# A change to a kernel

A Trainium2 kernel in raw Bass. Each change is traced through the code before it is run; then its result is given, and at the end why.

## The inputs

From the reference program:

~~~python
D_MODEL = 1024
BATCH = 1
SEQ = 256
DEPTH = 2
MEM_LEN = 256
EPS = 1e-6
N_EVEN = (DEPTH + 1) // 2
N_ODD = DEPTH // 2
MLSTM_HEADS = 4
MLSTM_DQK = 64
MLSTM_DV = 128
MLSTM_CHUNK = 64
GATE_SOFTCAP = 15.0
SB_HEADS = 4
SB_DH = 128
SB_BLOCK = 128
GDN_HEADS = 8
GDN_DK = 128
GDN_DV = 128
GDN_CONV = 4
GDN_CHUNK = 64
XA_HEADS = 4
XA_DH = D_MODEL // XA_HEADS
D_FF = 4 * D_MODEL
ML_QK = MLSTM_HEADS * MLSTM_DQK
ML_V = MLSTM_HEADS * MLSTM_DV
SB_W = SB_HEADS * SB_DH
AB_SIZES = (ML_QK, ML_QK, ML_V, ML_V, MLSTM_HEADS, MLSTM_HEADS, SB_W, SB_W, SB_W)
AB_IN = sum(AB_SIZES)
AB_OUT = ML_V + SB_W
GDN_QK = GDN_HEADS * GDN_DK
GDN_VW = GDN_HEADS * GDN_DV
GDN_CONV_CH = 2 * GDN_QK + GDN_VW
C_SIZES = (GDN_CONV_CH, GDN_VW, GDN_HEADS, GDN_HEADS)
C_IN = sum(C_SIZES)
N_MIXERS = 2
N_POOL_LAYERS = (DEPTH + 1) // 2
N_ATTN_LAYERS = DEPTH // 2
POOL_WINDOWS = (2, 4, 8, 16)
N_POOL_GROUPS = len(POOL_WINDOWS)
POOL_GC = D_MODEL // N_POOL_GROUPS
HEAD_DIM = 64
N_KV_HEADS = 4
def setup_inputs(seed=0):
    out = dict(first_inputs(seed))
    for name, value in second_inputs(seed + 1).items():
        if name != "x":
            out[name + "_2"] = value
    return out
def setup_inputs(seed=0):
    import zlib
    import numpy as np
    out = dict(_drawn_inputs(seed))
    spreads = {}
    factors = {'ab_b_i': 8.0,
     'ab_head_gain': 5.332,
     'c_head_gain': 7.505,
     'xa_norm': 8.0,
     'mem_norm': 8.0,
     'pool_b_2': 2.81,
     'attn_b_qkv_2': 4.14,
     'ffn_conv_b_2': 3.289}
    for name, (base, spread) in spreads.items():
        noise = np.random.default_rng([zlib.crc32(name.encode()), seed]).standard_normal(out[name].shape)
        drawn = base * np.exp(spread * noise) if base else spread * noise
        out[name] = jnp.asarray(drawn.astype(out[name].dtype))
    for name, factor in factors.items():
        out[name] = (out[name] * factor).astype(out[name].dtype)
    return out
~~~

## The kernel

This version passes the check below. Parts that the changes do not touch are left out, as marked.

~~~python
import math
import numpy as np
import concourse.bass as bass
from concourse import mybir
from contextlib import ExitStack
F32 = mybir.dt.float32
F32R = mybir.dt.float32r
ACT = mybir.ActivationFunctionType
ALU = mybir.AluOpType
AX = mybir.AxisListType
ds = bass.ds
P = 128
T = 256
TT = T // P
D = 1024
KT = D // P
RING = 4
NEG = -1e30
EPS = 1e-6
LEVELS = 7
WINDOWS = (2, 4, 8, 16)
SWA_HEADS = 16
FF = 4096
# ... lines 24 to 29 stand in the diff
def shape_constants():
    i, j = np.arange(P)[:, None], np.arange(P)[None, :]
    parts = {}
    parts["ident"] = i == j
    parts["ones"] = np.ones((P, P))
    parts["suffix"] = i >= j
    parts["causal_min"] = np.concatenate([np.where(i <= j, 0, NEG), np.zeros((P, P))], 1)
    parts["causal_add"] = np.where(i <= j, 0, NEG)
    parts["strict"] = i < j
    parts["strict_min"] = np.where(i < j, 0, NEG)
    for b in range(LEVELS):
        parts[f"level{b}"] = ((i >> (b + 1)) == (j >> (b + 1))) & (((i >> b) & 1) == 0) & (((j >> b) & 1) == 1)
    for h in range(8):
        parts[f"select{h}"] = np.repeat(i == h, P, 1)
    parts["unit_col"] = np.repeat(np.arange(79)[None, :] == 39, P, 0)
    s, t = np.arange(T)[:, None], np.arange(T)[None, :]
    for w in WINDOWS:
# ... lines 47 to 54 stand in the diff
        arrays.append(v.astype(np.float32))
        n += v.shape[1]
    return np.ascontiguousarray(np.concatenate(arrays, 1)), at
CONST, CONST_AT = shape_constants()
VECTORS = [
    [("mem_norm", 0, 8), ("mix_norm", 0, 16), ("xa_norm", 0, 16), ("mlp_norm", 0, 16), ("norm_mix_2", 0, 16),
# ... lines 61 to 67 left out
STREAM = [("memkv", 32), ("ab_in", 24), ("ab_o", 8), ("xq0", 8), ("xo0", 8), ("mlp0", 64),
          ("gdn_in", 32), ("gdn_o", 8), ("xq1", 8), ("xo1", 8), ("mlp1", 64),
          ("pool", 2), ("ffn0", 66), ("qkv", 12), ("swa_o", 8), ("ffn1", 66)]
UNIT0, UNITS = {}, 0
for _name, _n in STREAM:
    UNIT0[_name] = UNITS
    UNITS += _n
TURNS = ["mem", "ab", "ab_o", "xq0", "xo0", "mlp0", "gdn", "gdn_o", "xq1", "xo1", "mlp1", "pool", "ffn0", "swa",
# ... lines 76 to 82 stand in the diff
EVACS = [("memkv", 8), ("ab_in", 6), ("xq0", 2), ("gdn_in", 8), ("xq1", 2), ("qkv", 3)]
EVAC0, _n = {}, 0
for _name, _k in EVACS:
    EVAC0[_name] = _n
    _n += _k
def root_at(name):
    n = 0
    for k, (who, signals, _, _) in enumerate(ROOTS):
        n += signals
        if who == name:
            return n, k
    raise KeyError(name)
class Order:
    def __init__(self, eng, sem):
        self.eng, self.sem, self.count, self.turn = eng, sem, 0, 0
    def __call__(self, ins):
        ins.then_inc(self.sem, 1)
        self.count += 1
        self.eng.wait_ge(self.sem, self.turn + self.count)
    def loop(self, i, per):
        self.turn, self.start, self.per = i * per, self.count, per
    def end(self, turns):
        assert self.count - self.start == self.per, (self.count - self.start, self.per)
        self.turn, self.count = 0, self.start + turns * self.per
def program(nc, a, out):
    ctx = ExitStack()
    with ctx:
# ... lines 110 to 113 left out
        def at(name, shape, word, dt=F32):
            n = int(np.prod(shape))
            assert word + n <= SLAB, (name, word + n)
            return nc.alloc_sbuf_tensor_at(name, [P] + list(shape), dt, offset=first + 4 * word)
# ... lines 118 to 121 left out
        PS = ctx.enter_context(nc.psum_tensor("PS", [P, 8, 512], F32))
        x = sb("x", [TT, D])
        xn_at = place[0]
        xn = sb("xn", [TT, D])
        xt_at = place[0]
# ... lines 127 to 135 left out
        ss = sb("ss", [16])
        var = sb("var", [16])
        rstd = sb("rstd", [16])
        inv_ms = sb("inv_ms", [2])
        neghalf = sb("neghalf", [16])
        eps_col = sb("eps_col", [1])
        gbias = sb("gbias", [8])
        ffn_gain = sb("ffn_gain", [2, KT])
        sinks = sb("sinks", [SWA_HEADS])
        vbias = sb("vbias", [256])
        K1 = sb("K1", [KT, T])
        V1 = sb("V1", [TT, D])
        arena_at = place[0]
        shared_at = SLAB - 4096
        K0 = at("K0", [KT, T], shared_at)
        V0 = at("V0", [TT, D], shared_at + 2048)
# ... lines 152 to 157 stand in the diff
                self.tag, self.word, self.end = tag, start, end
            def __call__(self, name, *shape):
                t = at(f"{self.tag}_{name}", list(shape), self.word)
                self.word += (int(np.prod(shape)) + 7) // 8 * 8
                assert self.word <= self.end, (name, self.word - self.end)
                return t
        A = Arena("start")
        vec_rows = A("vec_rows", len(VECTORS), P)
        A = Arena("ab")
        ab_qk = A("qk", 4, T)
        ab_v = A("v", TT, 4, 132)
        ab_og = A("og", TT, 512)
        sb_q, sb_k = A("sq", 4, T), A("sk", 4, T)
        sb_v = A("sv", TT, 512)
# ... lines 172 to 183 left out
        A = Arena("xa")
# ... lines 185 to 188 left out
        A = Arena("mlp", end=shared_at - 4096)
        relu = A("relu", 2, 4, T)
        relu2 = A("relu2", 2, 4, T)
        A = Arena("glu", end=shared_at - 4096)
# ... lines 193 to 196 left out
        A = Arena("gd", end=SLAB)
# ... lines 198 to 207 left out
        A = Arena("gdc", start=over, end=SLAB)
        gd_pad = A("pad", 2, 4, 264)
        gd_acc = A("acc", 2, 4, T)
        gd_sq = [at("gd_sqq", [8, T], over - 2048), at("gd_sqk", [8, T], over - 4096)]
        gd_rows = at("gd_rows", [8, T], xn_at)
        gd_Y = at("gd_Y", [2, 8, P], xt_at)
        gd_S = at("gd_S", [8, P], xt_at + 2048)
        gd_vn = at("gd_vn", [8, P], xt_at + 3072)
        gd_o = xn
        gd_osqt = at("gd_osqt", [2, D], over + 2048)
        A = Arena("gds", start=arena_at + 19472, end=SLAB)
        gd_cols = A("cols", 7, 8)
        gd_eg, gd_beg, gd_kdc, gd_gl = A("eg", 8), A("beg", 8), A("kdc", 8), A("gl", 8)
        gd_nea, gd_last = A("nea", 8), A("last", 8)
        A = Arena("swa")
# ... lines 223 to 229 stand in the diff
        sw_qb = A("qb", 8)
        def C(name):
            n, w = CONST_AT[name]
            return const[:, n:n + w]
# ... lines 234 to 241 left out
        def vec(name, k, i=0):
            b, n = vec_at(name, k)
            return cols[:, b, ds(n + i, 1)] if not isinstance(i, int) else cols[:, b, n + i:n + i + 1]
        ident, ones = C("ident"), C("ones")
# ... lines 246 to 248 left out
        def sem(name):
            return ctx.enter_context(nc.semaphore(name))
        raw_landed = [sem(f"raw_landed{s}") for s in range(RING)]
        hi_done, lo_done, w_used = sem("hi_done"), sem("lo_done"), sem("w_used")
        const_landed, vec_landed, x_landed = sem("const_landed"), sem("vec_landed"), sem("x_landed")
        mem_landed, misc_landed, bc_landed = sem("mem_landed"), sem("misc_landed"), sem("bc_landed")
# ... lines 255 to 261 stand in the diff
        glu_in, glu_conv, glu_silued, glu_mult = sem("glu_in"), sem("glu_conv"), sem("glu_silued"), sem("glu_mult")
        (ab_gates, ab_f, ab_lnf, ab_rows_done, ab_turned, ab_args, ab_decayed, ab_scores, ab_probs, ab_outs, ab_norm,
         ab_sq, ab_mixed) = [sem(f"ab_{n}_s") for n in (
             "gates", "f", "lnf", "rows", "turned", "args", "decayed", "scores", "probs", "outs", "norm", "sq", "mixed")]
        sb_z, sb_kept, sb_lned, sb_sped, sb_cum, sb_arg, sb_w, sb_out = [
            sem(f"sb_{n}_s") for n in ("z", "kept", "ln", "sp", "cum", "arg", "w", "out")]
        xa_scores, xa_max, xa_exp, xa_probs, xa_turned, xa_pt_act, xa_pt_dve = [
            sem(f"xa_{n}_s") for n in ("scores", "max", "exp", "probs", "turned", "pt_act", "pt_dve")]
        (gd_conv, gd_free, gd_gates_s, gd_f, gd_lnf, gd_rows_s, gd_sqd, gd_sums, gd_rooted, gd_logs, gd_colt,
         gd_colk, gd_exps, gd_bcast, gd_args, gd_decayed, gd_kk, gd_qk, gd_vt, gd_tok, gd_scaled, gd_made, gd_masked,
         gd_yps, gd_ysb, gd_xps, gd_xnew, gd_fin_pe, gd_fin_act, gd_fin_dve, gd_mixed, gd_osq_s) = [
             sem(f"gd_{n}_s") for n in (
# ... lines 274 to 281 stand in the diff
        def halves(v, size, which):
            return v.rearrange("p h (a w t) -> p h a w t", w=2, t=size)[:, :, :, which, :]
        block = ctx.enter_context(nc.Block())
# ... lines 285 to 288 left out
        def _(sp):
            def load(u, src, i=0, per=0, halves=False):
                slot, n, _ = slot_of(u, i, per)
                if u >= RING:
                    sp.wait_ge(lo_done, n - RING + 1)
                dst = w_raw[:, slot].rearrange("p k (h n) -> p (k h) n", h=2) if halves else w_raw[:, slot]
                sp.dma_start(dst, src).then_inc(raw_landed[slot], 16)
# ... lines 296 to 330 left out
            sp.dma_start(const[:, :], a["const"]).then_inc(const_landed, 16)
            sp.dma_start(xn[:, :, :], a["mem"][0].rearrange("(t p) n -> p t n", p=P)).then_inc(mem_landed, 16)
            for b, rows in enumerate(VECTORS):
                n = 0
                for who, r0, count in rows:
                    src = a[who]
                    if len(src.shape) == 3:
                        src = src.rearrange("a b c -> (a b c)")
                    elif len(src.shape) == 2:
                        src = src.rearrange("a b -> (a b)")
                    src = src.rearrange("(r c) -> r c", c=P)[r0:r0 + count, :]
                    sp.dma_start(vec_rows[n:n + count, b, :], src).then_inc(vec_landed, 16)
                    n += count
            load_chunk(0, a["xa_wk"][0], 0)
            sp.dma_start(x[:, :, :], a["x"][0].rearrange("(t p) n -> p t n", p=P)).then_inc(x_landed, 16)
            sp.wait_ge(gate_zeroed, 1)
            abg = a["ab_w_in"][0].rearrange("(k p) n -> p k n", p=P)
            cg = a["c_w_in"][0].rearrange("(k p) n -> p k n", p=P)
            with nc.allow_non_contiguous_dma("gate columns and per-partition values"):
                for dst, src in (
# ... lines 351 to 359 left out
                    sp.dma_start(dst, src).then_inc(misc_landed, 16)
# ... lines 361 to 368 left out
            def cross(l):
                load_square(UNIT0[f"xq{l}"], a["xa_wq"][l])
                load_square(UNIT0[f"xo{l}"], a["xa_wo"][l])
                if l == 1:
                    sp.wait_ge(x_updates, X_COUNT["xq1"])
                    for k, who in enumerate(("final_norm", "norm_f_2", "pool_b_2", "pool_scale_2")):
                        src = a[who]
                        if len(src.shape) == 3:
                            src = src.rearrange("a b c -> a (b c)")
                        elif len(src.shape) == 1:
                            src = src.rearrange("(a n) -> a n", a=1)
                        sp.dma_start(bc[:, k, :], src.broadcast_to([P, D])).then_inc(bc_landed, 16)
# ... lines 381 to 384 left out
            def pool():
                for k in range(2):
                    u = UNIT0["pool"] + k
                    sp.wait_ge(lo_done, u - RING + 1)
                    sp.dma_start(w_raw[:, u % RING].rearrange("p g (k n) -> p (g k) n", k=2),
                                 a["pool_w_2"][0, 2 * k:2 * k + 2].rearrange("g (k p) n -> p (g k) n", p=P))\
                        .then_inc(raw_landed[u % RING], 16)
            def swa():
                with sp.Fori(0, 3) as i:
# ... lines 394 to 399 left out
            cross(1)
            load_mlp(UNIT0["mlp1"], a["mlp_w1"][1], a["mlp_w2"][1])
            pool()
# ... lines 403 to 411 stand in the diff
            pool.memset(gate_w[:, :, :, :], 0.0).then_inc(gate_zeroed, 1)
            pool.memset(f32(zeros[:, :]), 0.0).then_inc(pool_set, 1)
# ... lines 414 to 425 stand in the diff
            root("ab")
            root("ab_heads")
            root("xq0")
            root("mlp0")
            pool.wait_ge(x_updates, X_COUNT["gdn"])
            pool.memset(gd_pad[:, 0, :, 0:3], 0.0).then_inc(pool_set, 1)
            pool.memset(gd_pad[:, 1, :, 0:3], 0.0).then_inc(gd_free, 2)
            root("gdn")
            pool.wait_ge(gd_tok, 2)
            pool.wait_ge(gd_exps, 1)
            def by_column(v, column):
                return pool.tensor_tensor(v, v, column.unsqueeze(2).broadcast_to([P, 8, P]), ALU.mult)
            by_column(gd_kd[:, :, :], gd_kdc[:, :]).then_inc(gd_scaled, 1)
            for c in range(2):
                by_column(gd_bv[:, c], gd_cols[:, 2 + c]).then_inc(gd_scaled, 1)
            root("gdn_heads0")
# ... lines 442 to 449 stand in the diff
            root("swa")
            pool.wait_ge(x_updates, X_COUNT["ffn1"])
            pool.memset(glu_pad[:, :, :, 0:2], 0.0).then_inc(pool_set, 1)
            root("ffn1")
            root("final2")
        @block.scalar
        def _(act):
            order = Order(act, act_order)
            nxt = [0]
            def split(u, i=0, per=0):
# ... lines 460 to 463 left out
                act.activation(w_hi[:, slot], w_raw[:, slot], ACT.Copy).then_inc(hi_done, 1)
# ... lines 465 to 471 left out
            def squares(src, dst=None):
                for t in range(TT):
                    act.activation(xn[:, t] if dst is None else dst[:, 4 * t:4 * t + 4].rearrange("p k t -> p (k t)"), src[:, t], ACT.Square,
                                   accum_out=ss[:, t:t + 1]).then_inc(sq_done, 1)
            def activations(turn, gain):
                n = TURNS.index(turn)
                for b in range(4):
                    act.wait_ge(turned, 4 * n + b + 1)
# ... lines 480 to 488 stand in the diff
                act.wait_ge(x_updates, X_COUNT[name])
                squares(x)
            def square_evac(u0, evac, n=2):
# ... lines 492 to 499 left out
            def to_features(dst):
                return lambda i: act.activation(dst[:, ds(4 * i, 4), :].rearrange("p (b k) t -> p b k t", b=2),
                                                PS[:, ds(2 * i, 2), :].rearrange("p b (k t) -> p b k t", k=2), ACT.Copy)
            def to_tokens(dst, func=ACT.Copy):
                return lambda i: act.activation(dst[:, :, ds(512 * i, 512)], PS[:, ds(2 * i, 2), :], func)
# ... lines 505 to 510 stand in the diff
                square_evac(8 * k, kind(dst))
            def ab():
                act.wait_ge(x_landed, 16)
                norm("ab", lambda k: vec("mix_norm", k))
# ... lines 515 to 517 left out
                act.activation(ab_qk[:, 0:2], PS[:, 0, :].rearrange("p (k t) -> p k t", k=2), ACT.Copy)
                act.activation(ab_qk[:, 2:4], PS[:, 1, :].rearrange("p (k t) -> p k t", k=2), ACT.Copy,
                               scale=64 ** -0.5).then_inc(evac_act, 1)
# ... lines 521 to 528 left out
                act.activation(ab_v[:, :, :, 0:128], PS[:, 2:4, :].rearrange("p t (h d) -> p t h d", h=4),
                               ACT.Copy).then_inc(evac_act, 1)
# ... lines 531 to 537 left out
                act.activation(decay[:, :, :], decay[:, :, :], ACT.Exp).then_inc(ab_decayed, 1)
                splits(3)
                chunk_done(u + 15)
                act.activation(sb_q[:, :, :].rearrange("p (b k) t -> p b k t", b=2),
                               PS[:, 2:4, :].rearrange("p b (k t) -> p b k t", k=2), ACT.Copy,
                               scale=128 ** -0.5).then_inc(evac_act, 1)
                splits(1)
                act.wait_ge(ab_norm, 1)
                act.activation(hsq[:, :, :], hmix[:, :, 0:512], ACT.Square).then_inc(ab_sq, 1)
                splits(3)
                chunk_done(u + 19)
                act.activation(sb_k[:, :, :].rearrange("p (b k) t -> p b k t", b=2),
                               PS[:, 0:2, :].rearrange("p b (k t) -> p b k t", k=2), ACT.Copy).then_inc(evac_act, 1)
# ... lines 551 to 557 left out
                act.activation(sb_v[:, :, :], PS[:, 2:4, :], ACT.Copy).then_inc(evac_act, 1)
                act.wait_ge(sb_arg, 1)
                act.activation(sb_ln[:, :, :], sb_zs[:, :, :], ACT.Exp).then_inc(sb_w, 1)
                splits(1)
                act.wait_ge(sb_out, 1)
                act.activation(hmix[:, :, 512:].rearrange("p t (h d) -> p h t d", h=4),
                               PS[:, 0:4, :].rearrange("p h (t d) -> p h t d", t=2)[:, :, :, 0:128],
                               ACT.Copy).then_inc(ab_mixed, 1)
                activations("ab_o", lambda k: vec("ab_head_gain", k) if k < 4 else one_col)
                splits(8)
            def cross(l):
                late_norm(f"xq{l}", lambda k: vec("xa_norm", 8 * l + k))
                square_evac(UNIT0[f"xq{l}"], to_features(xa_q))
                def copy_pt(h):
                    act.wait_ge(xa_turned, 4 * l + h + 1)
                    act.activation(xa_pt[:, h], PS[:, h, :].rearrange("p (m t) -> p m t", m=2),
                                   ACT.Copy).then_inc(xa_pt_act, 1)
                for h in range(4):
                    act.wait_ge(xa_max, 4 * l + h + 1)
                    for t in range(TT):
                        act.activation(xa_p[:, h, t], PS[:, 4 + h, t * T:t * T + T], ACT.Exp, scale=xa_rs[:, t:t + 1],
                                       bias=xa_nm[:, 2 * h + t:2 * h + t + 1],
                                       accum_out=xa_s[:, 2 * h + t:2 * h + t + 1]).then_inc(xa_exp, 1)
# ... lines 581 to 584 left out
            def mlp(l):
# ... lines 586 to 588 left out
                def hidden(c, q, u_last, i, per):
# ... lines 590 to 594 left out
                    act.activation(hid_hi[:, q], relu[:, q], ACT.Square).then_inc(hid_hi_done, 1)
# ... lines 596 to 611 left out
            def glu(l):
# ... lines 613 to 617 left out
                def hidden(c, q, u_last, i, per, fill):
                    chunk_done(u_last, i, per)
                    src = PS[:, 2 * q:2 * q + 2, :].rearrange("p b (k t) -> p b k t", k=2)
# ... lines 621 to 632 left out
                    act.activation(hid_hi[:, q, 0:2], glu_prod[:, q], ACT.Copy).then_inc(hid_hi_done, 1)
# ... lines 634 to 653 left out
            def gdn():
# ... lines 655 to 672 left out
                for b in range(2):
                    act.activation(gd_sq[b][:, :, :], gd_qkv[:, 8 * b:8 * b + 8], ACT.Square).then_inc(gd_sqd, 1)
# ... lines 675 to 680 left out
                act.activation(gd_kd[:, :, :].rearrange("p (b k) t -> p b k t", b=2),
                               PS[:, 0:2, :].rearrange("p b (k t) -> p b k t", k=4), ACT.Copy).then_inc(gd_tok, 1)
                act.activation(gd_bv[:, :, :, :].rearrange("p c (b k) t -> p (c b) k t", k=4),
                               PS[:, 2:6, :].rearrange("p b (k t) -> p b k t", k=4), ACT.Copy).then_inc(gd_tok, 1)
# ... lines 685 to 696 left out
                act.activation(gd_kdc[:, :], gd_gl[:, :], ACT.Exp).then_inc(gd_exps, 1)
                act.wait_ge(gd_args, 1)
                act.activation(gd_U[:, :, :, :], gd_U[:, :, :, :], ACT.Exp).then_inc(gd_decayed, 1)
                splits(2)
                act.wait_ge(gd_args, 2)
                act.activation(gd_E[:, :, :, :], gd_E[:, :, :, :], ACT.Exp).then_inc(gd_decayed, 1)
                splits(1)
                chunk_done(u0 + 31)
                act.activation(gd_gate[:, :, 512:D], PS[:, 2:4, :], ACT.Silu).then_inc(evac_act, 1)
                splits(1)
                with act.Fori(0, LEVELS - 1) as i:
                    for g in range(2):
                        act.wait_ge(gd_yps, 2 * i + (g + 1))
                        act.activation(gd_Y[:, g].rearrange("p (b k) t -> p b k t", b=2), group_banks(g, 0),
                                       ACT.Copy).then_inc(gd_ysb, 1)
                for n, (dst, bank) in enumerate(((gd_vn, 0), (gd_S, 4), (gd_vn, 0))):
                    act.wait_ge(gd_fin_pe, n + 1 if n < 2 else 4)
                    act.activation(dst[:, :, :].rearrange("p (b k) t -> p b k t", b=2),
                                   PS[:, bank:bank + 2, :].rearrange("p b (k t) -> p b k t", k=4),
                                   ACT.Copy).then_inc(gd_fin_act, 1)
                    if n == 1:
                        order(act.activation(gd_o[:, 0].rearrange("p (b n) -> p b n", b=2), PS[:, 2:4, :], ACT.Copy))
                        act.activation(gd_osqt[:, 0], gd_o[:, 0], ACT.Square).then_inc(gd_osq_s, 1)
                act.wait_ge(gd_fin_pe, 5)
                act.activation(gd_o[:, 1].rearrange("p (b n) -> p b n", b=2), PS[:, 4:6, :], ACT.Copy).then_inc(gd_fin_act, 1)
                act.wait_ge(gd_fin_dve, 2)
                act.activation(gd_osqt[:, 1], gd_o[:, 1], ACT.Square).then_inc(gd_osq_s, 1)
                activations("gdn_o", lambda k: vec("c_head_gain", 0))
# ... lines 725 to 732 stand in the diff
                u0 = UNIT0["qkv"]
                act.wait_ge(sw_den, 1)
                for c in range(2):
                    splits(3)
                    chunk_done(u0 + 4 * c + 3)
                    for f in range(4):
                        last = act.activation(sw_q[:, 4 * c + f], PS[:, 2 * (c % 2) + f // 2, (f % 2) * T:(f % 2) * T + T],
                                              ACT.Identity, scale=0.125, bias=sw_qb[:, 4 * c + f:4 * c + f + 1])
# ... lines 741 to 744 left out
                for g in range(4):
                    r = slice(64 * (g % 2), 64 * (g % 2) + 64)
                    b, n = vec_at("attn_b_qkv_2", 8 + g // 2)
                    for half in range(2):
                        last = act.activation(sw_k[64 * half:64 * half + 64, g], PS[r, 0, (g // 2) * T:(g // 2) * T + T],
# ... lines 750 to 766 stand in the diff
            cross(0)
            mlp(0)
            gdn()
# ... lines 770 to 775 left out
            act.wait_ge(x_updates, X_COUNT["final2"])
            squares(x)
        @block.vector
        def _(dve):
# ... lines 780 to 790 left out
            def activations(turn, gain):
                n = TURNS.index(turn)
                for k in range(KT):
                    dve.wait_ge(xt_hi, 8 * n + 2 * (k // 2) + 2)
                    dve.scalar_tensor_tensor(XTl[:, k], PS[:, 4 + k // 2, (k % 2) * T:(k % 2) * T + T], gain(k),
# ... lines 796 to 803 stand in the diff
            def late_norm(name, gain):
                activations(name, gain)
            def square_splits(u0, n=2):
# ... lines 807 to 810 left out
            def square_add(u0):
                with dve.Fori(0, 2) as i:
# ... lines 813 to 816 left out
                    dve.tensor_tensor(xs, PS[:, ds(2 * i, 2), :], xs, ALU.add).then_inc(x_updates, 1)
                    split(u0 + RING + 3, i, 4)
                nxt[0] += 8
            def wide_add(u_last, late=None):
                if late:
                    dve.wait_ge(rstd_done, root_at(late)[1] + 1)
                    dve.tensor_tensor(inv_ms[:, :], rstd[:, 0:2], rstd[:, 0:2], ALU.mult).then_inc(squared, 1)
                    dve.wait_ge(squared, 1 if late == "mlp0" else 2)
                splits(3)
                dve.wait_ge(w_used, u_last + 1)
                for t in range(TT):
                    xs = x[:, t].rearrange("p (b n) -> p b n", b=2)
                    y = PS[:, 4 + 2 * t:6 + 2 * t, :]
                    if late:
                        add = dve.scalar_tensor_tensor(xs, y, inv_ms[:, t:t + 1], xs, ALU.mult, ALU.add)
                    else:
                        add = dve.tensor_tensor(xs, y, xs, ALU.add)
                    add.then_inc(x_updates, 1)
# ... lines 835 to 847 left out
            def ab():
# ... lines 849 to 853 left out
                dve.tensor_scalar(ab_rows[0:4, 1], PS[32:36, 7, 0:T], gbias[32:36, 0:1], None, ALU.add).then_inc(ab_f, 1)
# ... lines 855 to 888 left out
                dve.tensor_reduce(ss[:, 0:8], hsq[:, :, :].rearrange("p t (h d) -> p (t h) d", h=4), AX.X,
                                  ALU.add).then_inc(sq_done, 1)
# ... lines 891 to 900 left out
                dve.wait_ge(rstd_done, root_at("ab_heads")[1] + 1)
# ... lines 902 to 911 left out
            def cross(l):
                late_norm(f"xq{l}", lambda k: vec("xa_norm", 8 * l + k))
                square_splits(UNIT0[f"xq{l}"])
                dve.wait_ge(rstd_done, root_at(f"xq{l}")[1] + 1)
                dve.tensor_scalar(xa_rs[:, 0:2], rstd[:, 0:2], 1 / 16, None, ALU.mult)
                order(dve.tensor_scalar(xa_rs[:, 2:4], rstd[:, 0:2], -1 / 16, None, ALU.mult))
                def maxima(h):
                    dve.wait_ge(xa_scores, 4 * l + h + 1)
                    m = slice(2 * h, 2 * h + 2)
                    order(dve.tensor_reduce(xa_m[:, m], PS[:, 4 + h, :].rearrange("p (t s) -> p t s", t=2), AX.X,
                                            ALU.max))
                    dve.tensor_tensor(xa_nm[:, m], xa_m[:, m], xa_rs[:, 2:4], ALU.mult).then_inc(xa_max, 1)
                def normalise(h):
                    dve.wait_ge(xa_exp, 8 * l + 2 * h + 2)
                    order(dve.reciprocal(xa_r[:, 2 * h:2 * h + 2], xa_s[:, 2 * h:2 * h + 2]))
                    for t in range(TT):
                        last = dve.tensor_scalar(xa_p[:, h, t], xa_p[:, h, t], xa_r[:, 2 * h + t:2 * h + t + 1], None, ALU.mult)
                    last.then_inc(xa_probs, 1)
# ... lines 930 to 1016 left out
            def gdn():
# ... lines 1018 to 1056 left out
                dve.scalar_tensor_tensor(R[0:8, 5], R[0:8, 2], 0.5, R[0:8, 6], ALU.mult, ALU.add).then_inc(gd_logs, 1)
# ... lines 1058 to 1098 left out
                    dve.tensor_tensor(gd_XT[:, g], wide_mask("ident"), gd_um[:, g], ALU.subtract)
                    dve.wait_ge(gd_xps, g + 1)
                    dve.tensor_tensor(four(gd_X[:, g]), C("ident").unsqueeze(1).unsqueeze(1).broadcast_to([P, 2, 4, P]),
                                      group_banks(g, 0), ALU.subtract).then_inc(gd_xnew, 1)
# ... lines 1103 to 1125 left out
                def mixed(c):
# ... lines 1127 to 1129 left out
                    dve.tensor_reduce(ss[:, 0:8], gd_osqt[:, c].rearrange("p (h d) -> p h d", h=8), AX.X,
                                      ALU.add).then_inc(sq_done, 1)
                    dve.wait_ge(rstd_done, root_at(f"gdn_heads{c}")[1] + 1)
                    dve.tensor_tensor(gd_o[:, c].rearrange("p (h d) -> p h d", h=8), gate.rearrange("p (h d) -> p h d", h=8),
                                      rstd[:, 0:8].unsqueeze(2).broadcast_to([P, 8, P]), ALU.mult).then_inc(gd_mixed, 1)
# ... lines 1135 to 1138 left out
                for h in range(8):
                    o = gd_o[:, 1, h * P:(h + 1) * P]
                    last = dve.scalar_tensor_tensor(o, PS[:, 6 + h // 4, (h % 4) * P:(h % 4) * P + P], gd_eg[:, h:h + 1], o,
                                                    ALU.mult, ALU.add)
                last.then_inc(gd_fin_dve, 1)
                dve.wait_ge(gd_fin_dve, 2)
                mixed(1)
                activations("gdn_o", lambda k: vec("c_head_gain", 0))
# ... lines 1147 to 1157 stand in the diff
                    s = slice(512 * c, 512 * c + 512)
                    dve.wait_ge(w_used, UNIT0["pool"] + c + 1)
                    order(dve.tensor_tensor(xn[:, :, s], PS[:, 2 * c:2 * c + 2, :],
                                            bc[:, 2, s].unsqueeze(1).broadcast_to([P, 2, 512]), ALU.add))
                    order(dve.tensor_tensor(xn[:, :, s], xn[:, :, s], bc[:, 3, s].unsqueeze(1).broadcast_to([P, 2, 512]),
                                            ALU.mult))
                    dve.tensor_tensor(x[:, :, s], x[:, :, s], xn[:, :, s], ALU.add).then_inc(x_updates, 1)
            def swa():
                norm("swa", lambda k: vec("norm_mix_2", 8 + k))
                b, n = vec_at("attn_b_qkv_2", 0)
                dve.tensor_scalar(sw_qb[:, :], cols[:, b, n:n + 8], 0.125, None, ALU.mult).then_inc(sw_den, 1)
                u0 = UNIT0["qkv"]
                splits(12)
# ... lines 1171 to 1201 stand in the diff
            cross(0)
            mlp(0)
            gdn()
            cross(1)
# ... lines 1206 to 1210 left out
            dve.wait_ge(rstd_done, root_at("final2")[1] + 1)
            for t in range(TT):
                dve.scalar_tensor_tensor(xn[:, t], x[:, t], rstd[:, t:t + 1], bc[:, 1], ALU.mult, ALU.mult)\
                    .then_inc(xn_ready, 1)
        @block.tensor
        def _(pe):
            mm = pe.matmul
            def kt_pair_wait(turn, j):
                pe.wait_ge(xt_lo, 8 * TURNS.index(turn) + 2 * j + 2)
# ... lines 1220 to 1233 left out
            def feature_unit(slot, j, bank, i, tiles=4):
                for k in range(2):
                    kt = 2 * j + k
                    for f in range(tiles):
                        if isinstance(i, int):
                            dst = PS[:, bank + 2 * i + f // 2, (f % 2) * T:(f % 2) * T + T]
                        else:
                            dst = PS[:, ds(bank + 2 * i + f // 2, 1), (f % 2) * T:(f % 2) * T + T].rearrange("p a n -> p (a n)")
# ... lines 1242 to 1245 left out
            def chunk(u, turn, unit, bank, bank_i=0, i=0, per=0):
                for j in range(4):
                    slot, n, _ = slot_of(u + j, i, per)
                    if turn:
                        kt_pair_wait(turn, j)
                    pe.wait_ge(lo_done, n + 1)
                    unit(slot, j, bank, bank_i).then_inc(w_used, 1)
            def square(u0, turn, unit):
                with pe.Fori(0, 2) as i:
                    chunk(u0, turn, unit, 0, i, i, 4)
            def turn(name, src=xn, wait=lambda b: None):
                for b in range(4):
                    wait(b)
                    for k in range(2):
                        for t in range(TT):
                            f = 2 * b + k
                            last = pe.transpose(PS[:, 4 + b, k * T + t * P:k * T + t * P + P],
                                                src[:, t, f:D:KT] if name in ("ffn0", "ffn1") else
                                                src[:, t, f * P:f * P + P], ident)
# ... lines 1265 to 1272 stand in the diff
                for k in range(KT):
                    mm(PS[0:width, 7, 0:T], gate_w[:, which, k, 0:width], f32(XTh[:, k]), start=k == 0, stop=False)
                    last = mm(PS[0:width, 7, 0:T], gate_w[:, which, k, 0:width], f32(XTl[:, k]), start=False, stop=k == KT - 1)
# ... lines 1276 to 1278 left out
            for b, rows in enumerate(VECTORS):
                n = sum(count for _, _, count in rows)
                last = pe.transpose(PS[:, b // 4, (b % 4) * P:(b % 4) * P + n], vec_rows[0:n, b, :], ident[0:n, 0:n])
            last.then_inc(vec_turned, 1)
            norm("mem")
# ... lines 1284 to 1349 left out
            def cross(l):
# ... lines 1351 to 1365 left out
                for h in range(4):
# ... lines 1367 to 1371 left out
                    last.then_inc(turned, 1)
                square(UNIT0[f"xo{l}"], f"xo{l}", token_unit)
            def wide(name, n, wu):
                u0, h0 = UNIT0[name], HID0[name]
                def second(u, c, q, i, per):
                    pe.wait_ge(hid_lo_done, c + (h0 + 1))
                    for j in range(wu):
                        slot, nn, _ = slot_of(u + j, i, per)
                        pe.wait_ge(lo_done, nn + 1)
                        half = j % 2
# ... lines 1382 to 1525 left out
            def pool():
                pe.wait_ge(xn_ready, 2 * NORMS.index("pool") + 2)
                for b in range(4):
# ... lines 1529 to 1534 left out
                    last.then_inc(turned, 1)
                pe.wait_ge(evac_act, EVAC0["xq1"] + 2)
                for c in range(2):
                    u = UNIT0["pool"] + c
                    pe.wait_ge(lo_done, u + 1)
                    for g in range(2):
                        grp = 2 * c + g
                        kt_pair_wait("pool", grp)
# ... lines 1543 to 1548 left out
            def swa():
# ... lines 1550 to 1554 left out
                for j in range(4):
# ... lines 1556 to 1558 left out
                    for k in range(2):
                        kt = 2 * j + k
                        for t in range(TT):
                            s = slice(t * P, t * P + P)
                            last = three(PS[:, 1, t * T:t * T + T], XTh[:, kt, s], XTl[:, kt, s], w_hi[:, slot, k, T:512],
                                         w_lo[:, slot, k, T:512], kt == 0 and t == 0, kt == KT - 1)
                    last.then_inc(w_used, 1)
# ... lines 1566 to 1572 stand in the diff
                        q, k = sw_q[r, h // 2], sw_k[r, grp]
                        mm(PS[:, 4 + j, 0:P], q[:, 0:P], k[:, 0:P], start=True, stop=True)
                        last = mm(PS[:, 4 + j, P:384], q[:, P:T], k[:, 0:T], start=True, stop=True)
                    last.then_inc(sw_scores, 1)
                scores(0)
                pe.wait_ge(v_kept, 1)
                for grp in range(4):
                    if grp + 1 < 4:
                        scores(grp + 1)
                    pe.wait_ge(sw_probs, grp + 1)
                    if grp:
# ... lines 1584 to 1590 stand in the diff
                    for h in range(4 * b, 4 * b + 4):
                        f, r = h // 2, slice(64 * (h % 2), 64 * (h % 2) + 64)
                        o = (f % 2) * T
                        v = [sw_v[:, s, 64 * (h // 4):64 * (h // 4) + 64] for s in range(2)]
# ... lines 1595 to 1597 left out
                    last.then_inc(turned, 1)
# ... lines 1599 to 1627 left out
~~~

## The check

Each version is built for the chip and then run in the instruction-level simulator with its race detector on. The run must end, and the outputs must be finite and agree with the reference within bounds. A version can fail by a data race, a semaphore race, a deadlock, NaN or inf, wrong values, a read of memory that it has not written, or a refusal by the build. The simulator fills memory that was never written with NaN and refuses most reads of bytes that still belong to an earlier tile. The race detector takes semaphore waits and drains, with what follows from them, as order. Queue order serves between TensorE's matmuls and transposes, except in the row-tile case below; on another engine it does not order a compute instruction's write after an earlier compute instruction's read, whatever the distance. It also counts as data races, when nothing orders them, two engines on one PSUM bank and 32-partition quadrant, reads included; two matmuls from different row tiles of one tiling mode into one bank and quadrant; and two Pool instructions in which different Q7 cores both read or both write the same 16 partitions, the cores being counted from each operand's start partition. A wait on an engine's compute instruction covers its earlier compute instructions. Most reads of SBUF or PSUM bytes last written under another tensor's name are refused, padding included.

## Change 1, to the kernel above

~~~diff
--- before.py
+++ after.py
@@ -24,6 +24,7 @@
 GLU = 2816
 HID0 = {"mlp0": 0, "mlp1": FF // 512, "ffn0": 2 * (FF // 512), "ffn1": 2 * (FF // 512) + GLU // 256}
 NORMS = ["mem", "ab", "gdn", "pool", "ffn0", "swa", "ffn1"]
+NORMS_ACT = [name for name in NORMS if name != "pool"]
 XN_LAST = 2 * len(NORMS) + 2
 POOL_SET = {"start": 3, "ab": 4, "gdn": 5, "ffn0": 6, "ffn1": 7}
 MISC = 16 * 11
@@ -47,8 +48,7 @@
         m = ((s <= t) & (s > t - w)) / np.minimum(t + 1, w) - (s == t)
         parts[f"pool{w}"] = np.concatenate([m[:P], m[P:, P:]], 1)
     dist = np.concatenate([i - j, i + P - j, i - j], 1)
-    parts["dist"] = dist
-    parts["band_add"] = np.where((dist >= 0) & (dist < P), 0, NEG)
+    parts["dist"] = np.where((dist >= 0) & (dist < P), dist, -NEG)
     at, arrays, n = {}, [], 0
     for name, v in parts.items():
         at[name] = (n, v.shape[1])
@@ -76,7 +76,7 @@
          "swa_o", "ffn1"]
 ROOTS = [("mem", 2, 2, 1 / D), ("ab", 2, 2, 1 / D), ("ab_heads", 1, 8, 1 / 128), ("xq0", 2, 2, 1 / D),
          ("mlp0", 2, 2, 1 / D), ("gdn", 2, 2, 1 / D), ("gdn_heads0", 1, 8, 1 / 128), ("gdn_heads1", 1, 8, 1 / 128), ("xq1", 2, 2, 1 / D),
-         ("mlp1", 2, 2, 1 / D), ("final1", 2, 2, 1 / D), ("pool", 2, 2, 1 / D), ("ffn0", 2, 2, 1 / D),
+         ("mlp1", 2, 2, 1 / D), ("final1", 4, 2, 1 / D), ("ffn0", 2, 2, 1 / D),
          ("swa", 2, 2, 1 / D), ("ffn1", 2, 2, 1 / D), ("final2", 2, 2, 1 / D)]
 X_COUNT = {"ab": 0, "xq0": 2, "mlp0": 4, "gdn": 6, "xq1": 8, "mlp1": 10, "final1": 12, "pool": 14, "ffn0": 16,
            "swa": 18, "ffn1": 20, "final2": 22}
@@ -152,6 +152,7 @@
         bc = at("bc", [4, D], shared_at)
         hid_hi = at("hid_hi", [2, 4, T], shared_at - 4096, F32R)
         hid_lo = at("hid_lo", [2, 4, T], shared_at - 2048, F32R)
+        sq_junk = at("sq_junk", [KT, T], xt_at)
         K_of, V_of = [K0, K1], [V0, V1]
         class Arena:
             def __init__(self, tag, start=arena_at, end=shared_at):
@@ -223,7 +224,7 @@
         sw_q = A("q", KT, T)
         sw_k = A("k", 4, T)
         sw_v = A("v", TT, T)
-        sw_s = A("s", 4, 384)
+        sw_s = A("s", 2, 4, 384)
         sw_pt = A("pt", 16, 384)
         sw_m, sw_nm, sw_sum = A("m", 2, 16), A("nm", 2, 16), A("sum", 2, 16)
         sw_es, sw_r = A("es", 2, 16), A("r", 2, 16)
@@ -255,7 +256,8 @@
         out_landed, gate_zeroed, pool_set = sem("out_landed"), sem("gate_zeroed"), sem("pool_set")
         vec_turned, vec_kept = sem("vec_turned"), sem("vec_kept")
         x_updates, evac_act, v_kept = sem("x_updates"), sem("evac_act"), sem("v_kept")
-        sq_done, rstd_done, xn_ready, squared = sem("sq_done"), sem("rstd_done"), sem("xn_ready"), sem("squared")
+        sq_done, rstd_done, xn_ready, squared, gained = sem("sq_done"), sem("rstd_done"), sem("xn_ready"), sem("squared"), sem("gained")
+        xn_ready_act = sem("xn_ready_act")
         turned, xt_hi, xt_lo = sem("turned"), sem("xt_hi"), sem("xt_lo")
         act_order, dve_order, pool_order = sem("act_order"), sem("dve_order"), sem("pool_order")
         hid_in, hid_hi_done, hid_lo_done = sem("hid_in"), sem("hid_hi_done"), sem("hid_lo_done")
@@ -274,8 +276,8 @@
                  "conv", "free", "gates", "f", "lnf", "rows", "sqd", "sums", "rooted", "logs", "colt", "colk",
                  "exps", "bcast", "args", "decayed", "kk", "qk", "vt", "tok", "scaled", "made", "masked", "yps", "ysb",
                  "xps", "xnew", "fin_pe", "fin_act", "fin_dve", "mixed", "osq")]
-        sw_scores, sw_max, sw_exp, sw_probs, sw_turned, sw_pted, sw_den = [
-            sem(f"sw_{n}_s") for n in ("scores", "max", "exp", "probs", "turned", "pted", "den")]
+        sw_scores, sw_max, sw_exp, sw_probs, sw_turned, sw_pted, sw_den, sw_kept = [
+            sem(f"sw_{n}_s") for n in ("scores", "max", "exp", "probs", "turned", "pted", "den", "kept")]
         def group_banks(g, b):
             lo = 4 * (1 - g) + b
             return PS[:, lo:lo + 2, :].rearrange("p b (k t) -> p b k t", k=4)
@@ -403,9 +405,10 @@
             load_glu(UNIT0["ffn0"], a["ffn_w_in_2"][0], a["ffn_w_out_2"][0])
             swa()
             load_glu(UNIT0["ffn1"], a["ffn_w_in_2"][1], a["ffn_w_out_2"][1])
-            sp.wait_ge(xn_ready, XN_LAST)
-            sp.dma_start(out[0].rearrange("(t p) n -> p t n", p=P), xn[:, :, :]).then_inc(out_landed, 16)
-            sp.wait_ge(out_landed, 16)
+            for t in range(TT):
+                sp.wait_ge(xn_ready, XN_LAST - 1 + t)
+                sp.dma_start(out[0, t * P:t * P + P, :], xn[:, t, :]).then_inc(out_landed, 16)
+            sp.wait_ge(out_landed, 16 * TT)
         @block.gpsimd
         def _(pool):
             order = Order(pool, pool_order)
@@ -414,12 +417,16 @@
             pool.memset(neghalf[:, :], -0.5).then_inc(pool_set, 1)
             pool.memset(eps_col[:, :], EPS).then_inc(pool_set, 1)
             pool.wait_ge(pool_set, POOL_SET["start"])
-            def root(name):
+            def root(name, last=True):
                 signals, k = root_at(name)
                 _, _, n, scale = ROOTS[k]
                 pool.wait_ge(sq_done, signals)
                 order(pool.tensor_scalar(var[:, :n], ss[:, :n], scale, EPS, ALU.mult, ALU.add))
-                pool.tensor_tensor(rstd[:, :n], var[:, :n], neghalf[:, :n], ALU.pow).then_inc(rstd_done, 1)
+                power = pool.tensor_tensor(rstd[:, :n], var[:, :n], neghalf[:, :n], ALU.pow)
+                if last:
+                    power.then_inc(rstd_done, 1)
+                else:
+                    order(power)
             root("mem")
             pool.wait_ge(vec_kept, 1)
             pool.memset(ab_v[:, :, :, 128:129], 1.0).then_inc(pool_set, 1)
@@ -442,8 +449,12 @@
             root("gdn_heads1")
             root("xq1")
             root("mlp1")
-            root("final1")
-            root("pool")
+            root("final1", last=False)
+            order(pool.tensor_tensor(var[:, 2:4], rstd[:, 0:2], rstd[:, 0:2], ALU.mult))
+            order(pool.tensor_tensor(var[:, 2:4], var[:, 2:4], ss[:, 2:4], ALU.mult))
+            order(pool.tensor_scalar(var[:, 2:4], var[:, 2:4], 1 / D, EPS, ALU.mult, ALU.add))
+            order(pool.tensor_tensor(rstd[:, 2:4], var[:, 2:4], neghalf[:, 2:4], ALU.pow))
+            pool.tensor_tensor(rstd[:, 4:6], rstd[:, 2:4], rstd[:, 0:2], ALU.mult).then_inc(rstd_done, 1)
             pool.wait_ge(x_updates, X_COUNT["ffn0"])
             pool.memset(glu_pad[:, :, :, 0:2], 0.0).then_inc(pool_set, 1)
             root("ffn0")
@@ -480,9 +491,15 @@
                     for k in (2 * b, 2 * b + 1):
                         act.activation(XTh[:, k], PS[:, 4 + b, (k % 2) * T:(k % 2) * T + T], ACT.Copy,
                                        scale=gain(k)).then_inc(xt_hi, 1)
+            def scale_rows(name, src):
+                act.wait_ge(rstd_done, root_at(name)[1] + 1)
+                for half in range(2):
+                    s = slice(512 * half, 512 * half + 512)
+                    act.activation(xn[:, 1, s], src[:, 1, s], ACT.Copy, scale=rstd[:, 1:2]).then_inc(xn_ready_act, 1)
             def norm(name, gain):
                 act.wait_ge(x_updates, X_COUNT[name])
                 squares(x)
+                scale_rows(name, x)
                 activations(name, gain)
             def late_norm(name, gain):
                 activations(name, gain)
@@ -505,6 +522,7 @@
             splits(4)
             act.wait_ge(mem_landed, 16)
             squares(xn, dst=K0)
+            scale_rows("mem", xn)
             act.wait_ge(vec_kept, 1)
             activations("mem", lambda k: vec("mem_norm", k))
             for k, (dst, kind) in enumerate(((K0, to_features), (V0, to_tokens), (K1, to_features), (V1, to_tokens))):
@@ -725,8 +743,12 @@
                 splits(8)
             def pool():
                 act.wait_ge(x_updates, X_COUNT["final1"])
-                squares(x)
-                norm("pool", lambda k: vec("norm_mix_2", k))
+                squares(x, dst=sq_junk)
+                for t in range(TT):
+                    act.wait_ge(gained, t + 1)
+                    act.activation(sq_junk[:, 4 * t:4 * t + 4].rearrange("p k t -> p (k t)"), xn[:, t], ACT.Square,
+                                   accum_out=ss[:, 2 + t:3 + t]).then_inc(sq_done, 1)
+                activations("pool", lambda k: vec("norm_mix_2", k))
                 splits(2)
             def swa():
                 norm("swa", lambda k: vec("norm_mix_2", 8 + k))
@@ -750,17 +772,24 @@
                                               ACT.Identity, bias=cols[r, b, n:n + 1])
                 last.then_inc(evac_act, 1)
                 splits(1)
-                for grp in range(4):
+                def exps(grp):
                     act.wait_ge(sw_max, grp + 1)
-                    for t in range(2):
-                        act.activation(sw_es[:, t, 4 * grp:4 * grp + 4], sw_es[:, t, 4 * grp:4 * grp + 4], ACT.Exp)
+                    es = sw_es[:, :, 4 * grp:4 * grp + 4]
+                    act.activation(es, es, ACT.Exp)
+                    for t, s in ((0, slice(0, P)), (1, slice(P, 384))):
                         for j in range(4):
                             h = 4 * grp + j
-                            v = sw_s[:, j, 0:128] if t == 0 else sw_s[:, j, 128:384]
+                            v = sw_s[:, grp % 2, j, s]
                             act.activation(v, v, ACT.Exp, bias=sw_nm[:, t, h:h + 1],
                                            accum_out=sw_sum[:, t, h:h + 1]).then_inc(sw_exp, 1)
+                def copy_out(grp):
                     act.wait_ge(sw_turned, grp + 1)
                     act.activation(sw_pt[:, 4 * grp:4 * grp + 4], PS[:, 0:4, 0:384], ACT.Copy).then_inc(sw_pted, 1)
+                exps(0)
+                for grp in range(1, 4):
+                    exps(grp)
+                    copy_out(grp - 1)
+                copy_out(3)
                 activations("swa_o", lambda k: one_col)
                 splits(8)
             ab()
@@ -796,8 +825,9 @@
                                              f32(XTh[:, k]), ALU.mult, ALU.subtract).then_inc(xt_lo, 1)
             def scale_rows(name, src):
                 dve.wait_ge(rstd_done, root_at(name)[1] + 1)
-                for t in range(TT):
-                    dve.tensor_scalar(xn[:, t], src[:, t], rstd[:, t:t + 1], None, ALU.mult).then_inc(xn_ready, 1)
+                for half in range(2):
+                    s = slice(512 * half, 512 * half + 512)
+                    dve.tensor_scalar(xn[:, 0, s], src[:, 0, s], rstd[:, 0:1], None, ALU.mult).then_inc(xn_ready, 1)
             def norm(name, gain):
                 scale_rows(name, x)
                 activations(name, gain)
@@ -1147,11 +1177,14 @@
                 square_add(UNIT0["gdn_o"])
             def pool():
                 dve.wait_ge(bc_landed, 64)
+                for t in range(TT):
+                    dve.tensor_tensor(xn[:, t], x[:, t], bc[:, 0], ALU.mult).then_inc(gained, 1)
                 dve.wait_ge(rstd_done, root_at("final1")[1] + 1)
+                for t in range(TT):
+                    dve.tensor_scalar(xn[:, t], xn[:, t], rstd[:, 4 + t:5 + t], None, ALU.mult).then_inc(xn_ready, 1)
                 for t in range(TT):
                     dve.scalar_tensor_tensor(x[:, t], x[:, t], rstd[:, t:t + 1], bc[:, 0], ALU.mult, ALU.mult)\
                         .then_inc(x_updates, 1)
-                scale_rows("pool", x)
                 activations("pool", lambda k: vec("norm_mix_2", k))
                 splits(2)
                 for c in range(2):
@@ -1171,31 +1204,37 @@
                 dve.wait_ge(w_used, u0 + 12)
                 dve.tensor_tensor(sw_v[:, :, :], PS[:, 1, :].rearrange("p (t n) -> p t n", t=2),
                                   vbias[:, :].unsqueeze(1).broadcast_to([P, 2, T]), ALU.add).then_inc(v_kept, 1)
-                for grp in range(4):
-                    hs = slice(4 * grp, 4 * grp + 4)
+                def maxima(grp):
+                    hs, v = slice(4 * grp, 4 * grp + 4), sw_s[:, grp % 2]
                     dve.wait_ge(sw_scores, grp + 1)
-                    if grp:
-                        dve.wait_ge(sw_turned, grp)
+                    if grp >= 2:
+                        dve.wait_ge(sw_turned, grp - 1)
                     for j in range(4):
                         h = 4 * grp + j
-                        last = dve.scalar_tensor_tensor(sw_s[:, j], C("dist"), -float(2.0 ** (-8.0 / SWA_HEADS * (h + 1))),
+                        last = dve.scalar_tensor_tensor(v[:, j], C("dist"), -float(2.0 ** (-8.0 / SWA_HEADS * (h + 1))),
                                                         PS[:, 4 + j, 0:384], ALU.mult, ALU.add)
-                    order(last)
-                    order(dve.tensor_tensor(sw_s[:, :, :], sw_s[:, :, :],
-                                            C("band_add").unsqueeze(1).broadcast_to([P, 4, 384]), ALU.add))
-                    dve.tensor_reduce(sw_m[:, 0, hs], sw_s[:, :, 0:128], AX.X, ALU.max)
-                    order(dve.tensor_reduce(sw_m[:, 1, hs], sw_s[:, :, 128:384], AX.X, ALU.max))
+                    last.then_inc(sw_kept, 1)
+                    dve.wait_ge(sw_kept, grp + 1)
+                    dve.tensor_reduce(sw_m[:, 0, hs], v[:, :, 0:128], AX.X, ALU.max)
+                    order(dve.tensor_reduce(sw_m[:, 1, hs], v[:, :, 128:384], AX.X, ALU.max))
                     sk = sinks[:, hs].unsqueeze(1).broadcast_to([P, 2, 4])
                     order(dve.tensor_tensor(sw_m[:, :, hs], sw_m[:, :, hs], sk, ALU.max))
                     dve.tensor_scalar(sw_nm[:, :, hs], sw_m[:, :, hs], -1.0, None, ALU.mult)
                     dve.tensor_tensor(sw_es[:, :, hs], sk, sw_m[:, :, hs], ALU.subtract).then_inc(sw_max, 1)
+                def normalise(grp):
+                    hs, v = slice(4 * grp, 4 * grp + 4), sw_s[:, grp % 2]
                     dve.wait_ge(sw_exp, 8 * grp + 8)
                     order(dve.tensor_tensor(sw_r[:, :, hs], sw_sum[:, :, hs], sw_es[:, :, hs], ALU.add))
                     order(dve.reciprocal(sw_r[:, :, hs], sw_r[:, :, hs]))
                     for t, s in ((0, slice(0, 128)), (1, slice(128, 384))):
-                        last = dve.tensor_tensor(sw_s[:, :, s], sw_s[:, :, s],
+                        last = dve.tensor_tensor(v[:, :, s], v[:, :, s],
                                                  sw_r[:, t, hs].unsqueeze(2).broadcast_to([P, 4, s.stop - s.start]), ALU.mult)
                     last.then_inc(sw_probs, 1)
+                maxima(0)
+                for grp in range(1, 4):
+                    maxima(grp)
+                    normalise(grp - 1)
+                normalise(3)
                 activations("swa_o", lambda k: one_col)
                 square_add(UNIT0["swa_o"])
             ab()
@@ -1265,8 +1304,12 @@
                     last.then_inc(turned, 1)
             def norm(name):
                 if name in NORMS:
-                    pe.wait_ge(xn_ready, 2 * NORMS.index(name) + 2)
-                    turn(name)
+                    n, m = 2 * NORMS.index(name), 2 * NORMS_ACT.index(name)
+                    def halves_there(b):
+                        half = 1 if name in ("ffn0", "ffn1") else b // 2
+                        pe.wait_ge(xn_ready, n + half + 1)
+                        pe.wait_ge(xn_ready_act, m + half + 1)
+                    turn(name, xn, halves_there)
                 else:
                     turn(name, x, lambda b: pe.wait_ge(x_updates, X_COUNT[name] - 1 + b // 2))
             def gates(which, width):
@@ -1566,7 +1609,7 @@
                 pe.wait_ge(evac_act, e + 3)
                 def scores(grp):
                     if grp:
-                        pe.wait_ge(sw_max, grp)
+                        pe.wait_ge(sw_kept, grp)
                     for j in range(4):
                         h = 4 * grp + j
                         r = slice(64 * (h % 2), 64 * (h % 2) + 64)
@@ -1584,7 +1627,7 @@
                         pe.wait_ge(sw_pted, grp)
                     for j in range(4):
                         for b in range(3):
-                            last = pe.transpose(PS[:, j, b * P:b * P + P], sw_s[:, j, b * P:b * P + P], ident)
+                            last = pe.transpose(PS[:, j, b * P:b * P + P], sw_s[:, grp % 2, j, b * P:b * P + P], ident)
                     last.then_inc(sw_turned, 1)
                 pe.wait_ge(sw_pted, 4)
                 for b in range(4):
~~~

### Trace

**Step 1. Hunks in order.**
- `NORMS_ACT` is the norms without "pool".
- `dist` folds the band mask in as `-NEG`; `band_add` goes.
- `ROOTS`: "final1" takes 4 signals and "pool" is dropped.
- `sq_junk` [8, 256] sits at `xt_at`.
- `sw_s` doubles to [2, 4, 384].
- New semaphores: `gained`, `xn_ready_act`, `sw_kept`.
- SP stores the output in two DMAs.
- Pool `root` gains `last`; final1 grows a chain over `var[2:4]`, `rstd[2:6]`.
- ACT gains `scale_rows` (row 1, two halves); DVE keeps row 0.
- ACT/DVE `pool()` compute both norms from `x` and `xn = x * bc[:, 0]`.
- ACT and DVE swa loops are skewed by one group.
- PE `norm` waits by halves; `scores` waits `sw_kept`; transposes read `sw_s[:, grp % 2]`.

**Step 2. Norm counts.** DVE gives `xn_ready` 2 per norm: mem 2, ab 4, gdn 6, pool 8 (two `tensor_scalar` in `pool()`), ffn0 10, swa 12, ffn1 14, final 16. `XN_LAST` = 2·7+2 = 16, so SP waits 15 then 16, then `out_landed` 32, the full sum of both DMAs. PE pool waits 2·3+2 = 8, which matches. `xn_ready_act` reaches 2, 4, 6 for mem, ab, gdn and 8 after ffn0, where `NORMS_ACT.index("ffn0")` = 3 asks 7 or 8. ACT's calls in gdn and glu are left out; nothing printed contradicts them.

**Step 3. Do halves cover the transposes?** b = 0, 1 read columns 0..511 of both rows, needing n+1 and m+1; b = 2, 3 need n+2 and m+2. The ffn turns read stride 8 across the row and use half = 1 for every b. This holds.

**Step 4. ACT `scale_rows` hazards.** ACT's squares wrote junk into `xn[:, 1]` and then ACT rewrites it. `act.wait_ge(rstd_done, ...)` follows Pool, which waited `sq_done`, so both squares have completed. For mem the source is `xn` in place with squares sent to `K0`; the same chain orders it. Could Pool overwrite `rstd` while ACT reads column 1? The next root waits `sq_done` from later ACT squares, or for ab_heads and gdn_heads0 from a DVE reduce behind `ab_sq` or `gd_osq_s`, a later ACT instruction. Covered. A per-partition scale on `ACT.Copy` is an operand form the ScalarE page allows.

**Step 5. Root counts.** Signals for final1 are 4, replacing 2+2, so ffn0 and later totals stay. The `rstd_done` index drops by one for later roots, and Pool issues one increment fewer. Both come from `root_at`.

**Step 6. Arithmetic of final1.** With r1 = `rstd[0:2]` and S = sum((x·g)²) in `ss[2:4]`: var = r1²·S/D + EPS, r2 = var^-0.5, `rstd[4:6]` = r1·r2. DVE forms `xn = (x·g)·r1·r2` and `x = x·r1·g`. Both equal the old values. Each Pool dependency has an `order`, and `neghalf` has 16 columns.

**Step 7. `xn` and `x` in `pool()`.** DVE writes `xn` after only `bc_landed` 64. The last ACT write of `xn` was the mlp1 squares, and DVE already waited that root's `rstd_done` in `wide_add`. ACT reads `xn[:, t]` after `gained` t+1. DVE rewrites `xn` and `x` after final1's `rstd_done`, which follows all four ACT squares. No race there.

**Step 8. `sq_junk` against other users.** Its 2048 words lie in the `xt_at` region; the layout of XTh is left out. ACT begins at `x_updates` 12, which DVE gave after `w_used` for mlp1's last unit, so PE and DVE are finished with those bytes. The pool activations rewrite XTh before it is read.

**Step 9. `sq_junk` against itself.** `squares(x, dst=sq_junk)` writes words 0..1023 for t=0 and 1024..2047 for t=1. The next ACT instructions write `sq_junk[:, 4 * t:4 * t + 4]`: t=0 hits words 0..1023 again, t=1 hits 1024..2047 again. What orders write 3 after write 1? The only wait between is `act.wait_ge(gained, t + 1)`. `gained` comes from `dve.tensor_tensor(xn[:, t], x[:, t], bc[:, 0], ...)`, behind `bc_landed` and DVE's earlier work. None of that waits for the final1 `sq_done` increments. Pool waits `sq_done` only for all four, and ACT does not wait on Pool here. So no semaphore or drain stands between two writes of the same bytes on ACT. The stated detector grants queue order to TensorE only. Before the change, the second squares followed `x_updates` 14, itself behind `rstd_done`; that wait has gone. The values are junk, so only the detector can object. Its text names write after read explicitly and write after write only by its general rule.

**Step 10. swa, PE and DVE.**
- grp 0: `maxima(0)` takes scores 1 and gives kept 1; PE `scores(1)` waits kept 1; `maxima(1)` uses slot 1; `normalise(0)` waits exp 8; PE transposes slot 0 and gives turned 1.
- grp 2: `maxima(2)` waits scores 3 and `sw_turned` 1 before rewriting slot 0. PE issues `scores(2)` after kept 2, before it waits probs 2. No cycle.
- grp 3: `maxima(3)` waits scores 4 and turned 2; `normalise(3)` waits exp 32.

Banks 4–7 are read before `sw_kept`, so the next scores do not collide. DVE's wait on its own `sw_kept` orders the reduces after the writes.

**Step 11. swa, ACT.** exps(0), exps(1), copy_out(0) needs turned 1, which needs probs 1 and exp 8: already given. copy_out(3) needs turned 4, and PE needed pted 3, given by copy_out(2). `sw_es` is exponentiated before `sw_exp`, and `normalise` reads it afterwards.

**Step 12. Mask and space.** The smallest slope is 2^-8, so masked scores are about -3.9e27 and Exp gives 0; every row has a valid diagonal. The swa arena is 2048+1024+512+3072+6144+160+8 = 12968 words. The `gds` start of `arena_at + 19472` within SLAB puts `shared_at` at about `arena_at + 15480` or more. It fits. Any overlap with `hid_hi` and `hid_lo` would be separated by `x_updates` 18 and 20.

**Step 13. Weighing.** Counts, arithmetic, slots and banks hold. The one open place is step 9: two ACT writes to `sq_junk` with only `gained` between them, on every schedule. By the stated rule this should be reported as a data race. The doubt is whether write after write on one in-order engine is counted. The forecast leans to a race, with a pass close behind.

Verdict before the run: it fails with a data race (chance of passing: 46 in 100).

### Result

The version failed with a data race.

~~~text
RaceCondition: Single-core race (core 0)
READ(x_49) without proper synchronization with prior op WRITE(x_49) which is DVE instruction #676, but this READ is only synchronized with DVE instructions through #672.
Prior Instruction I-4944 : DVE TensorScalarPtr wait:S[w_used]>=264 out=[dt.float32@x_49_set:[[2048, 128], [1, 1024]]] in=[dt.float32@PS_set+2048:[[4096, 128], [1, 1024]], dt.float32@inv_ms_63_set:[[2, 128], [1, 1]], dt.float32@x_49_set:[[2048, 128], [1, 1024]]] op0=AluOpType.mult reverse0=False op1=AluOpType.add reverse1=False apply_transpose=False is_tensor_scalar_addr=False is_scalar_tensor_tensor=True is_tensor_tensor_scan=False negate_second_output=False  update:S[x_updates]++1
Current Instruction I-4949 : DVE TensorTensor wait:S[bc_landed]>=64 out=[dt.float32@xn_50_set:[[2048, 128], [1, 1024]]] in=[dt.float32@x_49_set:[[2048, 128], [1, 1024]], dt.float32@bc_74_set:[[4096, 128], [1, 1024]]] op=AluOpType.mult  update:S[gained]++1
~~~

## Trying a fix

Prior instruction I-4944 is DVE's last `add` in `wide_add` for mlp1, writing `x[:, 1]`, DVE #676. Current instruction I-4949 is the new `dve.tensor_tensor(xn[:, t], x[:, t], bc[:, 0], ALU.mult)`; it waits only for `bc_landed` 64 and knows DVE through #672. The removed order came from `rstd_done` of final1, which followed ACT's wait for `x_updates`. The new product runs before that wait, and queue order on DVE does not make the freshly written `x` readable. Step 7 checked `xn` only against ACT. DVE must wait for its own `x_updates` 12, the count that covers both rows. The same slip stands on ACT: squares 3 and 4 rewrite `sq_junk` behind `gained` alone, so ACT needs its own first two `sq_done`.

~~~diff
--- before.py
+++ after.py
@@ -745,4 +745,5 @@
                 act.wait_ge(x_updates, X_COUNT["final1"])
                 squares(x, dst=sq_junk)
+                act.wait_ge(sq_done, root_at("final1")[0] - 2)
                 for t in range(TT):
                     act.wait_ge(gained, t + 1)
@@ -1178,4 +1179,5 @@
             def pool():
                 dve.wait_ge(bc_landed, 64)
+                dve.wait_ge(x_updates, X_COUNT["final1"])
                 for t in range(TT):
                     dve.tensor_tensor(xn[:, t], x[:, t], bc[:, 0], ALU.mult).then_inc(gained, 1)
~~~

`X_COUNT["final1"]` is 12, reached by the write in I-4944, so the product follows both rows. The total of `sq_done` at final1 less 2 is reached by ACT's first two squares, so their writes end before `sq_junk` is reused. Neither wait needs anything issued later, and later increments come after the waits. No count or space changes. The remaining risk is another race hidden by this one, above all in the swa loops or the left-out code. Chance of passing: 83 in 100.

The patched version passed the check.

The run confirms that the reported pair is now ordered; the patched version was not run on a chip. The DVE line cures the fault, though 12 is one count more than row 0 needs. The ACT line was not tested alone and is not proven needed. "`add` in `wide_add` for mlp1, writing `x[:, 1]`" is false: I-4944 is the t = 0 add, on `x[:, 0]`, and raises the count to 11; the t = 1 add reaches 12.

## Why change 1 failed

The rule is the check's: on DVE a read after a write needs order from a wait or a drain, and queue order is neither. Before the change, final1's root gave that order ahead of the first read.

The VectorE page of the Trainium skill says the DRAIN does not make such a read safe, but one intervening DVE op removed the stale read in its measurements. Here two stand between for each row, so a chip is likely unharmed.

The trace in hindsight. The forecast of a data race came true by another cause: step 9 blamed two ACT writes to `sq_junk`, while the reported pair is a DVE write and read of `x`.

Step 7 decided wrongly. "No race there" is false: it checked `xn` and the later rewrite of `x`, but not the first read of `x`.

Step 13 is false in "The one open place is step 9"; step 7's place was open too.

Step 9's overlap is real arithmetic: words 0..1023 and 1024..2047 are written twice. Whether the check would report it stays open: the failing run stopped at another pair, and the patched version puts a wait for `sq_done` between the writes.

Step 2 is false in "asks 7 or 8": for ffn0 `halves_there` sets half = 1 for every b, so PE asks only 8, as step 3 says; the slip changes nothing. Steps 2, 4 and 8 touched left-out lines.

To carry over. When a new instruction on DVE, or on another engine except TensorE, is placed ahead of the wait that used to precede the first read of a tensor, find the same engine's last write of each operand and check that a remaining wait or drain covers it. A wait for a DMA covers no compute instruction that its issuing engine had not waited for or drained before issuing it.
